# A change to a kernel

A Trainium2 kernel in Tile. Each change is traced through the code before it is run; then its result is given, and at the end why.

## The inputs

From the reference program:

~~~python
D_MODEL = 1024
BATCH = 1
SEQ = 1024
DEPTH = 1
SSM_HEADDIM = 64
SSM_HEADS = 16
SSM_INNER = SSM_HEADS * SSM_HEADDIM
SSM_GROUPS = 2
SSM_HPG = SSM_HEADS // SSM_GROUPS
SSM_STATE = 64
CONV_K = 4
CHUNK = 128
CONV_DIM = SSM_INNER + 2 * SSM_GROUPS * SSM_STATE
ATT_HEADS = 8
ATT_HEADDIM = 128
ATT_INNER = ATT_HEADS * ATT_HEADDIM
Q_BLOCK = 128
N_BRANCHES = 2
EPS = 1e-6
IN_SPLITS = (SSM_INNER, CONV_DIM, SSM_HEADS, ATT_INNER, ATT_INNER, ATT_INNER, ATT_INNER, ATT_HEADS, N_BRANCHES * D_MODEL)
IN_COLS = int(sum(IN_SPLITS))
kernel_name = "hybrid_ssd_fox_gated_block"
_drawn_inputs = setup_inputs
def setup_inputs(seed: int = 0) -> dict:
    key = jax.random.key(seed)
    ks = jax.random.split(key, 20)
    d = D_MODEL
    x = jax.random.normal(ks[0], (BATCH, SEQ, d), jnp.float32)
    c = jax.random.normal(ks[1], (BATCH, d), jnp.float32)
    w_ada = jax.random.normal(ks[2], (d, 3 * d), jnp.float32) * d ** -0.5 * 0.5
    b_ada = jax.random.normal(ks[3], (3 * d,), jnp.float32) * 0.01
    norm_w = 1.0 + 0.05 * jax.random.normal(ks[4], (d,), jnp.float32)
    w_in = jax.random.normal(ks[5], (d, IN_COLS), jnp.float32) * d ** -0.5
    conv_w = jax.random.normal(ks[6], (CONV_K, CONV_DIM), jnp.float32) * 0.5
    conv_b = jax.random.normal(ks[7], (CONV_DIM,), jnp.float32) * 0.02
    dt0 = jnp.exp(jax.random.uniform(ks[8], (SSM_HEADS,), jnp.float32, np.log(1e-3), np.log(1e-1)))
    dt_bias = dt0 + jnp.log(-jnp.expm1(-dt0))
    a_log = jnp.log(jax.random.uniform(ks[9], (SSM_HEADS,), jnp.float32, 1.0, 16.0))
    d_skip = 1.0 + 0.1 * jax.random.normal(ks[10], (SSM_HEADS,), jnp.float32)
    ssm_norm_w = 1.0 + 0.05 * jax.random.normal(ks[11], (SSM_INNER,), jnp.float32)
    b_f = jnp.linspace(1.0, 6.0, ATT_HEADS, dtype=jnp.float32) + 0.1 * jax.random.normal(ks[12], (ATT_HEADS,), jnp.float32)
    b_gate = jax.random.normal(ks[13], (N_BRANCHES * d,), jnp.float32) * 0.01
    w_proj_ssm = jax.random.normal(ks[14], (SSM_INNER, d), jnp.float32) * SSM_INNER ** -0.5
    w_proj_att = jax.random.normal(ks[15], (ATT_INNER, d), jnp.float32) * ATT_INNER ** -0.5
    w_out = jax.random.normal(ks[16], (d, d), jnp.float32) * d ** -0.5
    final_norm_w = 1.0 + 0.05 * jax.random.normal(ks[17], (d,), jnp.float32)
    return {"x": x, "c": c, "w_ada": w_ada, "b_ada": b_ada, "norm_w": norm_w, "w_in": w_in,
            "conv_w": conv_w, "conv_b": conv_b, "dt_bias": dt_bias, "a_log": a_log, "d_skip": d_skip,
            "ssm_norm_w": ssm_norm_w, "b_f": b_f, "b_gate": b_gate, "w_proj_ssm": w_proj_ssm,
            "w_proj_att": w_proj_att, "w_out": w_out, "final_norm_w": final_norm_w}
def setup_inputs(seed=0):
    import zlib
    import numpy as np
    out = dict(_drawn_inputs(seed))
    spreads = {}
    factors = {'b_ada': 8.0,
     'norm_w': 4.486,
     'conv_b': 28.644,
     'd_skip': 200.0,
     'ssm_norm_w': 19.803,
     'b_gate': 32.01}
    for name, (base, spread) in spreads.items():
        noise = np.random.default_rng([zlib.crc32(name.encode()), seed]).standard_normal(out[name].shape)
        drawn = base * np.exp(spread * noise) if base else spread * noise
        out[name] = __import__('jax').numpy.asarray(drawn.astype(out[name].dtype))
    for name, factor in factors.items():
        out[name] = (out[name] * factor).astype(out[name].dtype)
    return out
~~~

## The kernel

This version passes the check below. Parts that the changes do not touch are left out, as marked.

~~~python
from contextlib import ExitStack
import numpy as np
import concourse.bass as bass
import concourse.tile as tile
from concourse import mybir
from concourse.masks import make_identity
F32 = mybir.dt.float32
F32R = mybir.dt.float32r
AF = mybir.ActivationFunctionType
ALU = mybir.AluOpType
PSUM = bass.MemoryType.PSUM
DRAM = bass.MemoryType.DRAM
P = 128
S = 1024
D = 1024
NK = 8
NC = 8
SH = 16
AH = 8
EPS = 1e-6
QSCALE = 128 ** -0.5
BIG = 3.0e38
WU = 560
# ... lines 24 to 31 stand in the diff
PAIRS += [(Z0 + j, Z0 + j + 1) for j in (4, 6)] + [(ZA0 + j, ZA0 + j + 1) for j in (0, 2, 4, 6)]
PAIRS += [(G0 + 12, G0 + 13), (G0 + 14, G0 + 15)]
R_C, R_SHIFT, R_SCALE, R_NW, R_SNW, R_BG, R_CB, R_CW = 0, 8, 16, 24, 32, 40, 56, 66
NROWS = 106
def build(ctx, tc, t):
    nc = tc.nc
    V, A, G, PE, SP = nc.vector, nc.scalar, nc.gpsimd, nc.tensor, nc.sync
    const = ctx.enter_context(tc.tile_pool(name="const", bufs=1))
    wp = ctx.enter_context(tc.tile_pool(name="wp", bufs=1))
    evp = ctx.enter_context(tc.tile_pool(name="evp", bufs=1))
    dram = ctx.enter_context(tc.tile_pool(name="dram", bufs=1, space=DRAM))
    mmp = ctx.enter_context(tc.tile_pool(name="mmp", bufs=3, space=PSUM))
    def f32(ap):
        return ap.bitcast(F32)
    def ev(name):
        return evp.tile([P, 1028], F32, tag="ev", bufs=4, name=name)
    def unit(src, n):
        raw = raw_tile()
        SP.dma_start(out=raw[:, :n], in_=src)
        return split(raw, hi_tile(), lo_tile(), n)
    def raw_tile():
        return wp.tile([P, WU], F32, tag="wr", bufs=4, name="wr")
    def hi_tile():
        return wp.tile([P, WU], F32R, tag="wh", bufs=5, name="wh")
    def lo_tile():
        return wp.tile([P, WU], F32R, tag="wl", bufs=5, name="wl")
    def split(raw, hi, lo, n, eng=G):
        A.copy(out=hi[:, :n], in_=raw[:, :n])
        eng.tensor_tensor(out=lo[:, :n], in0=raw[:, :n], in1=f32(hi[:, :n]), op=ALU.subtract)
        return hi, lo
    def mm_tile():
        return mmp.tile([P, 512], F32, tag="mm", name="mm")
    def c_half(hf, units, xh, xl, ps):
        hs = slice(hf * 512, (hf + 1) * 512)
        for k in range(8):
            hi, lo = units[k // 4]
            cs = slice((k % 4) * P, (k % 4 + 1) * P)
            PE.matmul(ps, lhsT=hi[:, cs], rhs=xh[k][:, hs], start=(k == 0), stop=False)
            PE.matmul(ps, lhsT=hi[:, cs], rhs=xl[k][:, hs], start=False, stop=False)
            PE.matmul(ps, lhsT=lo[:, cs], rhs=xh[k][:, hs], start=False, stop=(k == 7))
    def c_slab(src, slab, xh, xl, evac):
        units = [unit(src[slab, u], 512) for u in range(2)]
        for hf in range(2):
            ps = mm_tile()
            c_half(hf, units, xh, xl, ps)
            evac(slice(hf * 512, (hf + 1) * 512), ps)
    def t_slab(srcs, n, xh, xl, evac, per=None):
        us = [unit(s, 2 * n) for s in srcs]
        per = per or 512 // n
        st = 512 // per
        for tb0 in range(0, 8, per):
            ps = mm_tile()
            for i in range(per):
                ts = slice((tb0 + i) * P, (tb0 + i + 1) * P)
                o = ps[:, i * st:i * st + n]
                for k in range(8):
                    hi, lo = us[k // 2]
                    cs = slice((k % 2) * n, (k % 2 + 1) * n)
                    PE.matmul(o, lhsT=xh[k][:, ts], rhs=hi[:, cs], start=(k == 0), stop=False)
# ... lines 91 to 96 stand in the diff
    V.memset(ones, 1.0)
    tri = const.tile([P, P], F32, name="tri")
    G.affine_select(out=tri, in_=ones, pattern=[[1, P]], channel_multiplier=-1, base=0,
                    compare_op=ALU.is_ge, fill=0.0)
    mhalf = const.tile([P, 8], F32, name="mhalf")
    V.memset(mhalf, -0.5)
    cols = const.tile([P, NROWS], F32, name="cols")
    hb = const.tile([P, 40], F32, name="hb")
    dskip = const.tile([P, 8], F32, name="dskip")
    f_scr = dram.tile([64, P], F32, name="f_scr")
    a_scr = dram.tile([P, P], F32, name="a_scr")
    e_scr = dram.tile([P, P], F32, name="e_scr")
    r_scr = dram.tile([8, P], F32, name="r_scr")
    o_scr = [dram.tile([P, S], F32, name=f"o_scr{h}") for h in range(AH)]
    g_scr = [dram.tile([P, S], F32, name=f"g_scr{j}") for j in range(16)]
# ... lines 112 to 117 stand in the diff
    hctx = ExitStack()
    hpool = hctx.enter_context(tc.tile_pool(name="hpool", bufs=1))
    hh = [hpool.tile([P, S], F32R, name=f"hh{k}") for k in range(NK)]
    hl = [hpool.tile([P, S], F32R, name=f"hl{k}") for k in range(NK)]
    def gate_out(j):
        gt = ev("gt")
        def evac(hs, ps):
            A.activation(out=gt[:, hs], in_=ps, func=AF.Tanh, scale=0.5, bias=cols[:, R_BG + j:R_BG + j + 1])
        return evac, lambda: SP.dma_start(out=g_scr[j], in_=gt[:, :S])
    with tc.tile_pool(name="st", bufs=1, side="right") as st, \
            tc.tile_pool(name="stp", bufs=1, space=PSUM) as stp:
        vrow = st.tile([NROWS, P], F32, name="vrow")
        SP.dma_start(out=vrow, in_=t["vecs"])
        xts, was, uraw = {}, {}, {}
        def load_x(*tbs):
            for tb in tbs:
                xts[tb] = st.tile([P, D], F32, tag="xt", bufs=8, name="xt")
                SP.dma_start(out=xts[tb], in_=t["x"][tb * P:(tb + 1) * P, :])
        def load_ada(g):
            was[g] = st.tile([P, 8, 256], F32, tag="wa", bufs=5, name="wa")
            was["last"] = SP.dma_start(out=was[g], in_=t["w_ada"][g])
        def load_unit(slab, u):
            uraw[slab, u] = raw_tile()
            SP.dma_start(out=uraw[slab, u][:, :512], in_=t["w_c"][slab, u])
# ... lines 142 to 150 left out
        for slab in FIRST:
# ... lines 152 to 154 left out
        SP.dma_start(out=hb, in_=t["heads"].broadcast_to([P, 40]))
        dsb = st.tile([P, 16], F32, name="dsb")
        SP.dma_start(out=dsb, in_=t["d_skip"].broadcast_to([P, 16]))
        vps = stp.tile([P, 512], F32, tag="tp", bufs=1, name="tp")
        PE.transpose(out=vps[:, :NROWS], in_=vrow, identity=ident[:NROWS, :NROWS])
        V.tensor_copy(out=cols, in_=vps[:, :NROWS])
        V.tensor_scalar(out=cols[:, R_CB:NROWS], in0=cols[:, R_CB:NROWS], scalar1=0.5, scalar2=None, op0=ALU.mult)
        V.tensor_scalar(out=cols[:, R_BG:R_BG + 16], in0=cols[:, R_BG:R_BG + 16], scalar1=0.5, scalar2=None,
                        op0=ALU.mult)
        V.tensor_scalar(out=cols[:, R_SCALE:R_SCALE + 8], in0=cols[:, R_SCALE:R_SCALE + 8], scalar1=1.0, scalar2=None,
                        op0=ALU.add)
        tc_ = st.tile([P, 8], F32, name="tc_")
        A.activation(out=tc_, in_=cols[:, 0:8], func=AF.Tanh, scale=0.5)
        V.scalar_tensor_tensor(out=tc_, in0=tc_, scalar=1.0, in1=cols[:, 0:8], op0=ALU.add, op1=ALU.mult)
        V.tensor_scalar(out=cols[:, 0:8], in0=tc_, scalar1=0.5, scalar2=None, op0=ALU.mult)
        dv = dsb.rearrange("p (j two) -> p j two", two=2)
        V.tensor_copy(out=dskip[0:64], in_=dv[0:64, :, 0])
        V.tensor_copy(out=dskip[64:128], in_=dv[64:128, :, 1])
        ss = st.tile([P, 8], F32, name="ss")
        for tb in range(8):
# ... lines 175 to 184 left out
        for i, (slab, hf) in enumerate([(slab, hf) for hf in range(2) for slab in FIRST]):
            ups[slab, hf] = mm_tile() if i < 3 else stp.tile([P, 512], F32, tag="um", bufs=3, name="um")
        uhl = {}
        for u in range(2):
            for slab in FIRST:
                if slab == FIRST[2]:
                    e = evp.tile([P, 1028], F32R, tag="ev", bufs=4, name="e2")
                    hi, lo = e[:, :512], e[:, 512:1024]
                else:
                    hi, lo = hi_tile(), lo_tile()
                uhl.setdefault(slab, []).append(split(uraw[slab, u], hi, lo, 512))
        def ada_cols(k):
            cp = stp.tile([P, 512], F32, tag="cp", bufs=1, name="cp")
            acc = st.tile([P, 256], F32, tag="acc", bufs=2, name="acc")
# ... lines 199 to 207 left out
            a, sh = av[:, k:k + 1], sv[:, k:k + 1]
# ... lines 209 to 230 left out
        for hf in range(2):
# ... lines 232 to 234 left out
        for slab in FIRST:
            evac, store = gate_out(slab - G0)
# ... lines 237 to 243 left out
    def gate_slab(j):
        evac, store = gate_out(j)
        c_slab(t["w_c"], G0 + j, hh, hl, evac)
        store()
    def v_slab(pair, dtf=None):
        vt = []
        def evac(tb, ps):
            per = ps.shape[1]
            g, i = tb // 4, tb % 4
            if i == 0:
                vt.append(ev("vt")[:, :1024].rearrange("p (i c) -> p i c", i=4))
            A.copy(out=vt[g][:, i:i + per, :], in_=ps[:, :, 0:256])
            if dtf is not None:
                V.tensor_copy(out=dtf[:, tb:tb + per, :], in_=ps[:, :, 256:280])
            if i + per == 4:
                SP.dma_start(out=v_scr[pair][g], in_=vt[g])
# ... lines 260 to 264 left out
    with tc.tile_pool(name="pa", bufs=1, side="right") as pa, \
            tc.tile_pool(name="pap", bufs=1, space=PSUM) as pap:
        def dt_chain(dtf, tmp):
            def sl(i):
# ... lines 269 to 292 left out
            ps = pap.tile([P, 512], F32, tag="pp", bufs=5, name="pp")
# ... lines 294 to 299 left out
        def ssm_sums():
# ... lines 301 to 306 left out
            ps = pap.tile([P, 512], F32, tag="pp", bufs=5, name="pp")
# ... lines 308 to 323 left out
            ea = a[:, 512:640]
            A.activation(out=ea, in_=ps[:, 256:384], func=AF.Exp)
            SP.dma_start(out=e_scr, in_=ea)
        tta, ttb = [], []
        def pe_tile():
            return pa.tile([P, 512], F32, tag="pe", bufs=4, name="pe")
        def t_forms(k):
            th1, tl1, th2, tl2 = (pa.tile([P, S], F32R, name=f"t{n}{k}") for n in ("ha", "la", "hb", "lb"))
            b11, b12, b21, b22 = (pe_tile() for _ in range(4))
            lo, hi = slice(0, 512), slice(512, 1024)
            for b, kk, hs, eng in ((b11, k, lo, V), (b12, k, hi, G), (b22, k + 4, hi, G), (b21, k + 4, lo, V)):
                eng.tensor_tensor(out=b, in0=f32(hh[kk][:, hs]), in1=f32(hl[kk][:, hs]), op=ALU.add)
            V.tensor_tensor(out=b11, in0=b12, in1=b11, op=ALU.subtract)
            V.tensor_tensor(out=b12, in0=b22, in1=b12, op=ALU.subtract)
            V.tensor_tensor(out=b22, in0=b22, in1=b11, op=ALU.subtract)
            V.tensor_tensor(out=b21, in0=b21, in1=b22, op=ALU.subtract)
            for b, th, tl, hs, eng in ((b11, th1, tl1, lo, V), (b12, th1, tl1, hi, G), (b22, th2, tl2, hi, V),
                                       (b21, th2, tl2, lo, G)):
                split(b, th[:, hs], tl[:, hs], 512, eng)
            tta.append((th1, tl1))
            ttb.append((th2, tl2))
        banks = []
        def bank():
            banks.append(0)
# ... lines 348 to 407 stand in the diff
                A.activation(out=zt[:, hs], in_=ps, func=AF.Tanh, scale=0.5)
                V.scalar_tensor_tensor(out=zt[:, hs], in0=zt[:, hs], scalar=1.0, in1=ps, op0=ALU.add, op1=ALU.mult)
            return evac, lambda: SP.dma_start(out=scr, in_=zt[:, :S])
        def conv_out(j):
            xp = ev("xp")
            V.memset(xp[:, 0:3], 0.0)
            def evac(hs, ps):
                A.copy(out=xp[:, 3 + hs.start:3 + hs.stop], in_=ps)
            def store():
                v = ev("cv")[:, :S]
                V.tensor_scalar(out=v, in0=xp[:, 0:S], scalar1=cols[:, R_CW + j:R_CW + j + 1],
                                scalar2=cols[:, R_CB + j:R_CB + j + 1], op0=ALU.mult, op1=ALU.add)
                for i in range(1, 4):
                    V.scalar_tensor_tensor(out=v, in0=xp[:, i:i + S], scalar=cols[:, R_CW + 10 * i + j:R_CW + 10 * i + j + 1],
                                           in1=v, op0=ALU.mult, op1=ALU.add)
                A.activation(out=xp[:, :S], in_=v, func=AF.Tanh)
                V.scalar_tensor_tensor(out=v, in0=xp[:, :S], scalar=1.0, in1=v, op0=ALU.add, op1=ALU.mult)
                SP.dma_start(out=x_scr[j], in_=v)
            return evac, store
# ... lines 427 to 432 left out
                return silu_out(za_scr[s - ZA0])
            return gate_out(s - G0)
        tmp = ev("tmp")
        dtf = tmp[:, 0:192].rearrange("p (c n) -> p c n", n=24)
        v_slab(0, dtf)
        for k in range(4):
            t_forms(k)
# ... lines 440 to 450 stand in the diff
            return sdp.tile([P, 512], F32, tag="sp", bufs=4, name="sp")
        def x_in(j, name):
            x = sd.tile([P, S], F32, tag="xs", bufs=4, name=name)
            SP.dma_start(out=x, in_=x_scr[j])
            return x
        ch = sd.tile([P, S], F32R, name="ch")
        cl = sd.tile([P, S], F32R, name="cl")
        bh, bl = (sd.tile([P, S], F32R, tag="m4", bufs=3, name="m4") for _ in range(2))
        for j, hi, lo in ((8, bh, bl), (9, ch, cl)):
            split(x_in(j, "bc"), hi, lo, S, V)
        cb = [sd.tile([P, NC, P], F32, name=f"cb{g}") for g in range(2)]
        bt = sd.tile([P, NC - 1, 2, P], F32R, name="bt")
        for c in range(NC):
            tk = slice(c * P, (c + 1) * P)
            for g in range(2):
                gs = slice(g * 64, (g + 1) * 64)
                cps = sp()
                for i, (x, y) in enumerate(((bh, ch), (bh, cl), (bl, ch))):
                    PE.matmul(cps[:, 0:P], lhsT=x[gs, tk], rhs=y[gs, tk], start=(i == 0), stop=(i == 2))
                V.tensor_tensor(out=cb[g][:, c, :], in0=cps[:, 0:P], in1=tri, op=ALU.mult)
            if c < NC - 1:
                bps = sp()
                PE.transpose(out=bps[:, 0:P], in_=f32(bh[:, tk]), identity=ident)
                PE.transpose(out=bps[:, P:2 * P], in_=f32(bl[:, tk]), identity=ident)
                A.copy(out=bt[:, c], in_=bps[:, 0:256].rearrange("p (i c) -> p i c", i=2))
        def ssd_quad(qd, xs):
# ... lines 477 to 480 left out
            for c in range(NC):
# ... lines 482 to 529 left out
                if c > 0:
                    eb = sd.tile([P, 2, P], F32, tag="eb", bufs=2, name="eb")
# ... lines 532 to 550 left out
        def qk_spill(n, h):
            qt = ev("qt")
            def evac(hs, ps):
                A.activation(out=qt[:, hs], in_=ps, func=AF.Copy, scale=-QSCALE if n == "q" else 1.0)
# ... lines 555 to 558 left out
        for qd in range(4):
            xs = [x_in(j, "xs") for j in (2 * qd, 2 * qd + 1)]
            ssd_quad(qd, xs)
            for i, x in enumerate(xs):
                j = 2 * qd + i
                zt = sd.tile([P, S], F32, tag="zt", bufs=2, name="zt")
                SP.dma_start(out=zt, in_=z_scr[j])
                for hs in (slice(0, 512), slice(512, 1024)):
                    V.tensor_tensor(out=x[:, hs], in0=x[:, hs], in1=zt[:, hs], op=ALU.mult)
                    if j == 0:
                        A.activation(out=sacc[:, hs], in_=x[:, hs], func=AF.Square)
                    else:
                        A.activation(out=zt[:, hs], in_=x[:, hs], func=AF.Square)
                        G.tensor_tensor(out=sacc[:, hs], in0=sacc[:, hs], in1=zt[:, hs], op=ALU.add)
                SP.dma_start(out=u_scr[j], in_=x)
# ... lines 574 to 576 left out
        for tb in range(8):
            PE.matmul(rps[:, 2 * tb:2 * tb + 1], lhsT=sacc[:, tb * P:(tb + 1) * P], rhs=ones[:, 0:1],
                      start=True, stop=True)
        rc = const.tile([P, 8], F32, name="rc")
        V.tensor_scalar(out=rc, in0=rps[:, 0:16].rearrange("p (a two) -> p a two", two=2)[:, :, 0],
                        scalar1=1.0 / 1024, scalar2=4 * EPS, op0=ALU.mult, op1=ALU.add)
        G.tensor_tensor(out=rc, in0=rc, in1=mhalf, op=ALU.pow)
        rtp = sp()
        PE.transpose(out=rtp[0:8, 0:P], in_=rc, identity=ident)
        rr = const.tile([8, P], F32, name="rr")
        V.tensor_copy(out=rr, in_=rtp[0:8, 0:P])
# ... lines 588 to 619 stand in the diff
            qh, ql, kh, kl = (at.tile([P, S], F32R, tag=n, bufs=2, name=n) for n in ("qh", "ql", "kh", "kl"))
            def q_evac(hs, ps):
                A.activation(out=qh[:, hs], in_=ps, func=AF.Copy, scale=-QSCALE)
                V.scalar_tensor_tensor(out=ql[:, hs], in0=ps, scalar=-QSCALE, in1=f32(qh[:, hs]),
                                       op0=ALU.mult, op1=ALU.subtract)
            def k_evac(hs, ps):
                A.copy(out=kh[:, hs], in_=ps)
                V.tensor_tensor(out=kl[:, hs], in0=ps, in1=f32(kh[:, hs]), op=ALU.subtract)
            for n, slab, evac, hi, lo in (("q", Q0 + h, q_evac, qh, ql), ("k", K0 + h, k_evac, kh, kl)):
                if (n, h) in SPILL:
                    qt = ev("qt")
                    SP.dma_start(out=qt[:, :S], in_=qk_scr[n, h])
                    split(qt, hi, lo, S)
                else:
                    c_slab(t["w_c"], slab, hh, hl, evac)
            return qh, ql, kh, kl
        def z_load(h):
            zg = ev("zg")
            SP.dma_start(out=zg[:, :S], in_=za_scr[h])
            return zg
        def v_load(pair):
            vh, vl = [], []
            for g in range(2):
                vt = ev("vt")[:, :1024].rearrange("p (i c) -> p i c", i=4)
                SP.dma_start(out=vt, in_=v_scr[pair][g])
                vh.append(at.tile([P, 4, 256], F32R, tag="vh", bufs=3, name="vh"))
                vl.append(at.tile([P, 4, 256], F32R, tag="vl", bufs=3, name="vl"))
                split(vt, vh[g], vl[g], 4)
            return vh, vl
        def attend(h, q, vhl, zg):
# ... lines 650 to 654 left out
            for qq in (3, 2, 1, 0):
                prs = {}
                for b in (2 * qq + 1, 2 * qq):
# ... lines 658 to 676 left out
                    G.tensor_scalar(out=pr[:, :n], in0=pr[:, :n], scalar1=sm[:, 1:2], scalar2=0.5,
# ... lines 678 to 680 left out
                for jp in range(qq + 1):
# ... lines 682 to 687 left out
                    for kb, b, o in blocks:
                        PE.transpose(out=tp[:, o:o + P], in_=prs[b][:, kb * P:(kb + 1) * P], identity=ident)
                    pth = at.tile([P, 512], F32R, tag="pth", bufs=2, name="pth")
                    ptl = at.tile([P, 512], F32R, tag="ptl", bufs=2, name="ptl")
                    A.copy(out=pth[:, :w], in_=tp[:, :w])
                    V.tensor_tensor(out=ptl[:, :w], in0=tp[:, :w], in1=f32(pth[:, :w]), op=ALU.subtract)
                    for kb in (2 * jp, 2 * jp + 1):
                        d = (kb % 2) * 256
                        o0 = 128 if (last and kb % 2) else 0
                        m = 256 - o0
                        for i, (x, y) in enumerate(((vh, pth), (vl, pth), (vh, ptl))):
                            PE.matmul(pv[:, o0:256], lhsT=x[kb // 4][:, kb % 4, vs], rhs=y[:, d:d + m],
                                      start=(kb == 0 and i == 0), stop=(kb == 2 * qq + 1 and i == 2))
# ... lines 701 to 719 stand in the diff
        return x4p.tile([P, S], dtype, tag="x4", bufs=7, name=name)
# ... lines 721 to 779 stand in the diff
        for sl4 in range(4):
            ccs = slice(sl4 * 256, (sl4 + 1) * 256)
            def evac(tb0, ps):
                for i in range(ps.shape[1]):
                    tb = tb0 + i
                    r = rt[tb]
                    tm = ev("tm")
                    V.tensor_tensor(out=tm[:, 0:256], in0=ps[:, i, 0:256], in1=gb[:, ccs], op=ALU.mult)
                    V.tensor_tensor(out=r[:, ccs], in0=r[:, ccs], in1=tm[:, 0:256], op=ALU.add)
                    if sl4 == 2:
                        A.activation(out=tm[:, 256:1024], in_=r[:, 0:768], func=AF.Square, accum_out=qq[:, tb, 0:1])
                        V.tensor_scalar(out=qq[:, tb, 0:1], in0=qq[:, tb, 0:1], scalar1=1.0 / D, scalar2=EPS,
                                        op0=ALU.mult, op1=ALU.add)
                        G.tensor_tensor(out=r[:, 0:768], in0=r[:, 0:768], in1=fw[:, 0:768], op=ALU.mult)
                    if sl4 == 3:
                        A.activation(out=tm[:, 0:256], in_=r[:, ccs], func=AF.Square, accum_out=qq[:, tb, 1:2])
                        V.tensor_scalar(out=qq[:, tb, 1:2], in0=qq[:, tb, 1:2], scalar1=1.0 / D,
                                        scalar2=qq[:, tb, 0:1], op0=ALU.mult, op1=ALU.add)
                        G.tensor_tensor(out=qq[:, tb, 1:2], in0=qq[:, tb, 1:2], in1=mhalf[:, 0:1], op=ALU.pow)
                        V.tensor_tensor(out=r[:, ccs], in0=r[:, ccs], in1=fw[:, ccs], op=ALU.mult)
                        A.activation(out=r[:, 0:512], in_=r[:, 0:512], func=AF.Copy, scale=qq[:, tb, 1:2])
                        V.tensor_scalar(out=r[:, 512:1024], in0=r[:, 512:1024], scalar1=qq[:, tb, 1:2], scalar2=None,
                                        op0=ALU.mult)
                        SP.dma_start(out=t["out"][tb * P:(tb + 1) * P, :], in_=r)
            t_slab([t["w_o"][sl4, u] for u in range(4)], 256, mh_, ml_, evac, 1 if sl4 == 3 else 2)
    rctx.close()
    finx.close()
# ... lines 807 to 812 stand in the diff
    m = w.shape[1]
    return np.ascontiguousarray(w.reshape(2, 4, 128, m, 4, 256).transpose(4, 0, 2, 1, 3, 5)).reshape(4, 2, 128, 4, 256 * m)
def _t_units(w, c):
    n = w.shape[1] // c
    return np.ascontiguousarray(w.reshape(4, 2, 128, n, c).transpose(3, 0, 2, 1, 4)).reshape(n, 4, 128, 2 * c)
def kernel(**inputs):
    import concourse.bacc as bacc
    from concourse.bass_utils import run_bass_kernel_spmd
    i = {k: np.asarray(v) for k, v in inputs.items()}
    w = i["w_in"]
    wz, wxbc, wdt = w[:, 0:1024], w[:, 1024:2304], w[:, 2304:2320]
    wq, wk, wv, wza = w[:, 2320:3344], w[:, 3344:4368], w[:, 4368:5392], w[:, 5392:6416]
    wf, wg = w[:, 6416:6424], w[:, 6424:8472]
    b_ada = i["b_ada"]
    arrays = {
        "x": np.ascontiguousarray(i["x"].reshape(S, D)),
        "w_ada": _ada_blocks(np.stack([i["w_ada"][:, 1024:2048], i["w_ada"][:, 0:1024]], axis=1)),
        "w_gate": _ada_groups(i["w_ada"][:, 2048:3072].reshape(1024, 1, 1024)),
# ... lines 831 to 838 stand in the diff
                                i["conv_b"].reshape(10, 128), i["conv_w"].reshape(40, 128)], axis=0),
        "heads": np.concatenate([i["dt_bias"], i["b_f"], i["a_log"]]).reshape(1, 40),
        "d_skip": np.ascontiguousarray(i["d_skip"].reshape(1, 16)),
        "b_gate_ada": np.ascontiguousarray(b_ada[2048:3072].reshape(1, 1024)),
        "final_norm_w": np.ascontiguousarray(i["final_norm_w"].reshape(1, 1024)),
    }
    nc = bacc.Bacc("TRN2", target_bir_lowering=False, num_devices=1)
    t = {k: nc.dram_tensor(k, a.shape, mybir.dt.from_np(a.dtype), kind="ExternalInput").ap() for k, a in arrays.items()}
    t["out"] = nc.dram_tensor("out", (S, D), F32, kind="ExternalOutput").ap()
# ... lines 848 to 850 left out
    return r.results[0]["out"].reshape(1, S, D)
~~~

## The check

Each version is built for the chip and then run in the instruction-level simulator with its race detector on. The run must end, and the outputs must be finite and agree with the reference within bounds. A version can fail by a data race, a semaphore race, a deadlock, NaN or inf, wrong values, a read of memory that it has not written, or a refusal by the build. The simulator fills memory that was never written with NaN and refuses most reads of bytes that still belong to an earlier tile. Tile gives a tile its slot at its first write; tiles of one tag take their slots in the order in which the code first writes them, while other ready work may be reordered; a deadlock over slots is found when the kernel is built.

## Change 1, to the kernel above

~~~diff
--- before.py
+++ after.py
@@ -24,8 +24,10 @@
 Z0, XB0, Q0, K0, ZA0, G0 = 0, 8, 18, 26, 34, 42
 FIRST = (G0, G0 + 1, G0 + 2)
 SPILL = (("q", 0), ("k", 0), ("k", 2), ("k", 4), ("q", 7), ("k", 7))
-SB = (3, 4, 3)
+SB = (2, 4, 4)
+GROWS = (3, 6, 9, 12)
 HCLOSE = 6
+UF = (0, 1, 2, 3)
 FILL = [[0], [1, 2], [3, 4, 5], [6, 7, 8]]
 PAIRS = [(G0 + 4, G0 + 5), (XB0 + 8, XB0 + 9), (G0 + 6, G0 + 7), (XB0, XB0 + 1), (Z0, Z0 + 1), (XB0 + 2, XB0 + 3),
          (Z0 + 2, Z0 + 3), (XB0 + 4, XB0 + 5), (G0 + 8, G0 + 9), (XB0 + 6, XB0 + 7), (G0 + 10, G0 + 11)]
@@ -91,6 +93,51 @@
                     PE.matmul(o, lhsT=xh[k][:, ts], rhs=lo[:, cs], start=False, stop=False)
                     PE.matmul(o, lhsT=xl[k][:, ts], rhs=hi[:, cs], start=False, stop=(k == 7))
             evac(tb0, ps.rearrange("p (i c) -> p i c", i=per))
+    def c_pair(wa, wb, forms, evac_a, evac_b, bank, stage, s_raw, s_hi, s_lo):
+        c, lo, hi = slice(0, 512), slice(0, 512), slice(512, 1024)
+        def raw_in(src):
+            r = raw_tile()
+            SP.dma_start(out=r[:, c], in_=src)
+            return r
+        def a_form(raw):
+            return split(raw, hi_tile(), lo_tile(), 512)
+        def s_form(raw):
+            return split(raw, s_hi(), s_lo(), 512)
+        a11, a21, a22 = raw_in(wa[0]), raw_in(wb[0]), raw_in(wb[1])
+        s1 = s_raw()
+        V.tensor_tensor(out=s1[:, c], in0=a21[:, c], in1=a22[:, c], op=ALU.add)
+        a12 = raw_in(wa[1])
+        f1, f4, f2 = a_form(a11), a_form(a22), a_form(a12)
+        V.tensor_tensor(out=a21[:, c], in0=a11[:, c], in1=a21[:, c], op=ALU.subtract)
+        V.tensor_tensor(out=a11[:, c], in0=s1[:, c], in1=a11[:, c], op=ALU.subtract)
+        V.tensor_tensor(out=a12[:, c], in0=a12[:, c], in1=a11[:, c], op=ALU.subtract)
+        f3, f6, f7, f5 = s_form(a12), s_form(a11), a_form(a21), s_form(s1)
+        def prod(f, name):
+            ps = bank()
+            for k, (xh, xl) in enumerate(forms[name]):
+                w = slice(k * P, (k + 1) * P)
+                PE.matmul(ps, lhsT=f[0][:, w], rhs=xh, start=(k == 0), stop=False)
+                PE.matmul(ps, lhsT=f[0][:, w], rhs=xl, start=False, stop=False)
+                PE.matmul(ps, lhsT=f[1][:, w], rhs=xh, start=False, stop=(k == 3))
+            return ps
+        u2, u3 = stage()
+        A.copy(out=u2, in_=prod(f1, "B11"))
+        p4 = prod(f4, "T4")
+        ps = prod(f2, "B21")
+        V.tensor_tensor(out=ps, in0=ps, in1=u2, op=ALU.add)
+        evac_a(lo, ps)
+        p3 = prod(f3, "B22")
+        yield
+        V.tensor_tensor(out=u2, in0=prod(f6, "T2"), in1=u2, op=ALU.add)
+        V.tensor_tensor(out=u3, in0=prod(f7, "T3"), in1=u2, op=ALU.add)
+        V.tensor_tensor(out=p4, in0=p4, in1=u3, op=ALU.add)
+        evac_b(lo, p4)
+        ps = prod(f5, "T1")
+        V.tensor_tensor(out=u2, in0=ps, in1=u2, op=ALU.add)
+        V.tensor_tensor(out=ps, in0=ps, in1=u3, op=ALU.add)
+        evac_b(hi, ps)
+        V.tensor_tensor(out=p3, in0=p3, in1=u2, op=ALU.add)
+        evac_a(hi, p3)
     ident = const.tile([P, P], F32, name="ident")
     make_identity(nc, ident)
     ones = const.tile([P, P], F32, name="ones")
@@ -112,6 +159,10 @@
     z_scr = [dram.tile([P, S], F32, name=f"z_scr{j}") for j in range(8)]
     za_scr = [dram.tile([P, S], F32, name=f"za_scr{j}") for j in range(8)]
     x_scr = [dram.tile([P, S], F32, name=f"x_scr{j}") for j in range(10)]
+    gate_scr = dram.tile([1, D], F32, name="gate_scr")
+    f_forms = [{n: dram.tile([P, w], F32, name=f"{n}{b}_scr{i}") for n, w in
+                (("B1", S), ("B22", 512), ("T4", 512), ("T23", S), ("T1", 512))}
+               for b in "uo" for i in range(4)]
     u_scr = [dram.tile([P, S], F32, name=f"u_scr{j}") for j in range(8)]
     qk_scr = {(n, h): dram.tile([P, S], F32, name=f"{n}_scr{h}") for n, h in SPILL}
     v_scr = [[dram.tile([P, 4, 256], F32, name=f"v_scr{j}_{g}") for g in range(2)] for j in range(4)]
@@ -348,60 +399,29 @@
             if len(banks) % 8 in (1, 2, 3):
                 return mm_tile()
             return pap.tile([P, 512], F32, tag="pp", bufs=5, name="pp")
-        def c_pair(sa, sb, evac_a, evac_b):
-            def raw_in(slab, u):
-                r = raw_tile()
-                SP.dma_start(out=r[:, :512], in_=t["w_c"][slab, u])
-                return r
-            def s_tile(tag, dtype, bufs):
-                return pa.tile([P, 512], dtype, tag=tag, bufs=bufs, name=tag)
-            def a_form(raw):
-                return split(raw, hi_tile(), lo_tile(), 512)
-            def s_form(raw):
-                return split(raw, s_tile("sh", F32R, SB[1]), s_tile("sl", F32R, SB[2]), 512)
-            a11, a21, a22, a12 = raw_in(sa, 0), raw_in(sb, 0), raw_in(sb, 1), raw_in(sa, 1)
-            c = slice(0, 512)
-            s1, s2, s4 = (s_tile("sr", F32, SB[0]) for _ in range(3))
-            V.tensor_tensor(out=s1, in0=a21[:, c], in1=a22[:, c], op=ALU.add)
-            V.tensor_tensor(out=s2, in0=s1, in1=a11[:, c], op=ALU.subtract)
-            V.tensor_tensor(out=a21[:, c], in0=a11[:, c], in1=a21[:, c], op=ALU.subtract)
-            V.tensor_tensor(out=s4, in0=a12[:, c], in1=s2, op=ALU.subtract)
-            f1 = a_form(a11)
-            f6 = s_form(s2)
-            f7 = a_form(a21)
-            f5 = s_form(s1)
-            f4 = a_form(a22)
-            f2 = a_form(a12)
-            f3 = s_form(s4)
-            def prod(f, xs, k0, hf):
-                ps = bank()
-                hs = slice(hf * 512, (hf + 1) * 512)
-                for k in range(4):
-                    w = slice(k * P, (k + 1) * P)
-                    xh, xl = xs[k0 + k]
-                    PE.matmul(ps, lhsT=f[0][:, w], rhs=xh[:, hs], start=(k == 0), stop=False)
-                    PE.matmul(ps, lhsT=f[0][:, w], rhs=xl[:, hs], start=False, stop=False)
-                    PE.matmul(ps, lhsT=f[1][:, w], rhs=xh[:, hs], start=False, stop=(k == 3))
-                return ps
-            h = list(zip(hh, hl))
-            lo, hi = slice(0, 512), slice(512, 1024)
-            x1, u2, u3, u4 = pe_tile(), pe_tile(), pe_tile(), pe_tile()
-            A.copy(out=x1, in_=prod(f1, h, 0, 0))
-            V.tensor_tensor(out=u2, in0=prod(f6, ttb, 0, 1), in1=x1, op=ALU.add)
-            V.tensor_tensor(out=u3, in0=prod(f7, tta, 0, 1), in1=u2, op=ALU.add)
-            ps = prod(f5, tta, 0, 0)
-            V.tensor_tensor(out=u4, in0=ps, in1=u2, op=ALU.add)
-            V.tensor_tensor(out=ps, in0=ps, in1=u3, op=ALU.add)
-            evac_b(hi, ps)
-            ps = prod(f4, ttb, 0, 0)
-            V.tensor_tensor(out=ps, in0=ps, in1=u3, op=ALU.add)
-            evac_b(lo, ps)
-            ps = prod(f2, h, 4, 0)
-            V.tensor_tensor(out=ps, in0=ps, in1=x1, op=ALU.add)
-            evac_a(lo, ps)
-            ps = prod(f3, h, 4, 1)
-            V.tensor_tensor(out=ps, in0=ps, in1=u4, op=ALU.add)
-            evac_a(hi, ps)
+        def s_tile(tag, dtype, bufs):
+            return lambda: pa.tile([P, 512], dtype, tag=tag, bufs=bufs, name=tag)
+        s_rings = s_tile("sr", F32, SB[0]), s_tile("sh", F32R, SB[1]), s_tile("sl", F32R, SB[2])
+        def gate_row(g):
+            acc = pe_tile()
+            row = pe_tile()[0:1]
+            SP.dma_start(out=row[:, 0:256], in_=t["b_gate_ada"][:, g * 256:(g + 1) * 256])
+            for hf in range(2):
+                wa = ev("wga")[:, :1024].rearrange("p (k c) -> p k c", k=4)
+                SP.dma_start(out=wa, in_=t["w_gate"][g, hf])
+                for kk in range(4):
+                    k = hf * 4 + kk
+                    if k == 0:
+                        V.tensor_scalar(out=acc[:, 0:256], in0=wa[:, kk, :], scalar1=cols[:, k:k + 1], scalar2=None,
+                                        op0=ALU.mult)
+                    else:
+                        V.scalar_tensor_tensor(out=acc[:, 0:256], in0=wa[:, kk, :], scalar=cols[:, k:k + 1],
+                                               in1=acc[:, 0:256], op0=ALU.mult, op1=ALU.add)
+            ps = pap.tile([P, 512], F32, tag="pp", bufs=5, name="pp")
+            PE.matmul(ps[0:1, 0:256], lhsT=ones[:, 0:1], rhs=acc[:, 0:256], start=True, stop=True)
+            V.tensor_tensor(out=row[:, 0:256], in0=ps[0:1, 0:256], in1=row[:, 0:256], op=ALU.add)
+            V.tensor_scalar(out=row[:, 0:256], in0=row[:, 0:256], scalar1=0.5, scalar2=None, op0=ALU.mult)
+            SP.dma_start(out=gate_scr[:, g * 256:(g + 1) * 256], in_=row[:, 0:256])
         def silu_out(scr):
             zt = ev("zt")
             def evac(hs, ps):
@@ -440,11 +460,21 @@
         gate_slab(3)
         dt_chain(dtf, tmp)
         ssm_sums()
-        for sa, sb in PAIRS:
+        q0, q1 = slice(0, 512), slice(512, 1024)
+        forms = {"B11": [(hh[k][:, q0], hl[k][:, q0]) for k in range(4)],
+                 "B21": [(hh[k][:, q0], hl[k][:, q0]) for k in range(4, 8)],
+                 "B22": [(hh[k][:, q1], hl[k][:, q1]) for k in range(4, 8)],
+                 "T1": [(h[:, q0], l[:, q0]) for h, l in tta], "T3": [(h[:, q1], l[:, q1]) for h, l in tta],
+                 "T4": [(h[:, q0], l[:, q0]) for h, l in ttb], "T2": [(h[:, q1], l[:, q1]) for h, l in ttb]}
+        for n, (sa, sb) in enumerate(PAIRS):
             (ea, fa), (eb, fb) = slab_out(sa), slab_out(sb)
-            c_pair(sa, sb, ea, eb)
+            for _ in c_pair([t["w_c"][sa, u] for u in range(2)], [t["w_c"][sb, u] for u in range(2)], forms, ea, eb,
+                            bank, lambda: (pe_tile(), pe_tile()), *s_rings):
+                pass
             fa()
             fb()
+            if n in GROWS:
+                gate_row(GROWS.index(n))
     with tc.tile_pool(name="sd", bufs=1, side="right") as sd, \
             tc.tile_pool(name="sdp", bufs=1, space=PSUM) as sdp:
         def sp():
@@ -588,32 +618,74 @@
         SP.dma_start(out=r_scr, in_=rr)
     rctx, finx = ExitStack(), ExitStack()
     m0p = rctx.enter_context(tc.tile_pool(name="m0p", bufs=1, side="right"))
-    uh, ul, m1 = [], [], []
-    def u_load():
-        fp = finx.enter_context(tc.tile_pool(name="fin", bufs=1))
-        def finl(name, dtype=F32):
-            return fp.tile([P, S], dtype, tag="finl", bufs=16, name=name)
-        rb = ev("rb")[:, :S]
-        SP.dma_start(out=rb, in_=r_scr.rearrange("(o c) l -> o (c l)", o=1).broadcast_to([P, S]))
-        for j in range(8):
-            uh.append(finl("uh", F32R))
-            ul.append(finl("ul", F32R))
-            nw = cols[:, R_SNW + j:R_SNW + j + 1]
-            ut = ev("ut")
-            SP.dma_start(out=ut[:, :S], in_=u_scr[j])
-            for hs in (slice(0, 512), slice(512, 1024)):
-                (G if j % 2 else V).tensor_tensor(out=ut[:, hs], in0=ut[:, hs], in1=rb[:, hs], op=ALU.mult)
-                A.activation(out=uh[j][:, hs], in_=ut[:, hs], func=AF.Copy, scale=nw)
-                V.scalar_tensor_tensor(out=ul[j][:, hs], in0=ut[:, hs], scalar=nw, in1=f32(uh[j][:, hs]),
-                                       op0=ALU.mult, op1=ALU.subtract)
-        return finl
-    def ssm_proj(j, m):
-        gt = ev("gt")
-        SP.dma_start(out=gt[:, :S], in_=g_scr[j])
-        def evac(hs, ps):
-            V.scalar_tensor_tensor(out=m[:, hs], in0=gt[:, hs], scalar=1.0, in1=ps, op0=ALU.add, op1=ALU.mult)
-        c_slab(t["w_ps"], j, uh, ul, evac)
-        m1.append(m)
+    m1 = []
+    def make_forms(i, scr, out, rb=None):
+        lo, hi = slice(0, 512), slice(512, 1024)
+        e0, e1 = ev("e0")[:, :S], ev("e1")[:, :S]
+        for n, e in enumerate((e0, e1)):
+            SP.dma_start(out=e, in_=scr[2 * i + n])
+            if rb is not None:
+                nw = cols[:, R_SNW + 2 * i + n:R_SNW + 2 * i + n + 1]
+                V.scalar_tensor_tensor(out=e, in0=e, scalar=nw, in1=rb, op0=ALU.mult, op1=ALU.mult)
+                SP.dma_start(out=out["B1"][:, n * 512:(n + 1) * 512], in_=e[:, lo])
+        if rb is not None:
+            SP.dma_start(out=out["B22"], in_=e1[:, hi])
+        tt = ev("tt")[:, :S]
+        G.tensor_tensor(out=tt[:, hi], in0=e1[:, hi], in1=e0[:, hi], op=ALU.subtract)
+        G.tensor_tensor(out=e0[:, hi], in0=e0[:, hi], in1=e0[:, lo], op=ALU.subtract)
+        G.tensor_tensor(out=tt[:, lo], in0=e1[:, hi], in1=e0[:, hi], op=ALU.subtract)
+        G.tensor_tensor(out=e1[:, lo], in0=e1[:, lo], in1=tt[:, lo], op=ALU.subtract)
+        SP.dma_start(out=out["T23"], in_=tt)
+        SP.dma_start(out=out["T1"], in_=e0[:, hi])
+        SP.dma_start(out=out["T4"], in_=e1[:, lo])
+    def load_left(scr, new, raw):
+        forms = {n: [] for n in ("B11", "B21", "T4", "B22", "T1", "T2", "T3")}
+        lo, hi = slice(0, 512), slice(512, 1024)
+        for names in (("B11", "B21"), ("T4", "B22")):
+            for i in range(4):
+                r = raw()[:, :S]
+                if names[0] == "B11":
+                    if "B1" in scr[i]:
+                        SP.dma_start(out=r, in_=scr[i]["B1"])
+                    else:
+                        SP.dma_start(out=r[:, lo], in_=o_scr[2 * i][:, lo])
+                        SP.dma_start(out=r[:, hi], in_=o_scr[2 * i + 1][:, lo])
+                else:
+                    SP.dma_start(out=r[:, lo], in_=scr[i]["T4"])
+                    SP.dma_start(out=r[:, hi], in_=scr[i]["B22"] if "B22" in scr[i] else o_scr[2 * i + 1][:, hi])
+                h, l = split(r, new("fh", F32R), new("fl", F32R), S, (V, G)[i % 2])
+                for n, q in zip(names, (lo, hi)):
+                    forms[n].append((h[:, q], l[:, q]))
+        return forms
+    def load_right(scr, forms, new, raw):
+        lo, hi = slice(0, 512), slice(512, 1024)
+        for i in range(4):
+            r = raw()[:, :S]
+            SP.dma_start(out=r, in_=scr[i]["T23"])
+            h, l = split(r, new("fh", F32R), new("fl", F32R), S, (V, G)[i % 2])
+            forms["T2"].append((h[:, lo], l[:, lo]))
+            forms["T3"].append((h[:, hi], l[:, hi]))
+        for i in range(2):
+            r = raw()[:, :S]
+            for n, q in enumerate((lo, hi)):
+                SP.dma_start(out=r[:, q], in_=scr[2 * i + n]["T1"])
+            h, l = split(r, new("fh", F32R), new("fl", F32R), S, (V, G)[i % 2])
+            forms["T1"] += [(h[:, lo], l[:, lo]), (h[:, hi], l[:, hi])]
+    def proj_pair(w, p, forms, gate0, out, bank):
+        gts = []
+        for n in range(2):
+            gts.append(ev("gt"))
+            SP.dma_start(out=gts[n][:, :S], in_=g_scr[gate0 + 2 * p + n])
+        st = ev("stage")
+        evs = [lambda hs, ps, n=n: out(2 * p + n, hs, gts[n][:, hs], ps) for n in range(2)]
+        return c_pair([w[2 * p, u] for u in range(2)], [w[2 * p + 1, u] for u in range(2)], forms, evs[0], evs[1],
+                      bank, lambda: (st[:, 0:512], st[:, 512:1024]), raw_tile, hi_tile, lo_tile)
+    def ssm_out(j, hs, g, ps):
+        V.scalar_tensor_tensor(out=m1_tile(j)[:, hs], in0=g, scalar=1.0, in1=ps, op0=ALU.add, op1=ALU.mult)
+    def m1_tile(j):
+        if len(m1) <= j:
+            m1.append(x4(f"m{j}") if j else m0p.tile([P, S], F32, tag="m0", bufs=1, name="m0"))
+        return m1[j]
     with tc.tile_pool(name="at", bufs=1, side="right") as at, \
             tc.tile_pool(name="atp", bufs=1, space=PSUM) as atp:
         def qk_slab(h):
@@ -701,19 +773,30 @@
                 o = zg[:, qq * 256:(qq + 1) * 256]
                 V.tensor_tensor(out=o, in0=pv[:, :256], in1=o, op=ALU.mult)
             SP.dma_start(out=o_scr[h], in_=zg[:, :S])
+        rb = m0p.tile([P, S], F32, tag="m0", bufs=1, name="rb")
+        SP.dma_start(out=rb, in_=r_scr.rearrange("(o c) l -> o (c l)", o=1).broadcast_to([P, S]))
+        u_forms, o_forms = f_forms[0:4], [{n: f[n] for n in ("T4", "T23", "T1")} for f in f_forms[4:8]]
         qkt = qk_slab(0)
         vv = v_load(0)
         for h in range(AH):
             if h == HCLOSE:
                 hctx.close()
-                finl = u_load()
+                fp = finx.enter_context(tc.tile_pool(name="fin", bufs=1))
+                def finl(name, dtype=F32):
+                    return fp.tile([P, S], dtype, tag="finl", bufs=16, name=name)
+                fu = load_left(u_forms, finl, lambda: ev("raw"))
             zg = z_load(h)
             attend(h, qkt, vv, zg)
             if h < AH - 1:
                 if h % 2:
                     vv = v_load((h + 1) // 2)
                 qkt = qk_slab(h + 1)
-        ssm_proj(0, m0p.tile([P, S], F32, name="m0"))
+            if h in UF:
+                make_forms(UF.index(h), u_scr, u_forms[UF.index(h)], rb)
+            if h in (1, 3, 5):
+                make_forms(h // 2, o_scr, o_forms[h // 2])
+        first = proj_pair(t["w_ps"], 0, fu, 0, ssm_out, mm_tile)
+        next(first)
     x4p = rctx.enter_context(tc.tile_pool(name="x4p", bufs=1, side="right"))
     frp = rctx.enter_context(tc.tile_pool(name="frp", bufs=1, side="right"))
     def x4(name, dtype=F32):
@@ -721,59 +804,40 @@
     def finr(name, dtype=F32):
         return frp.tile([P, S], dtype, tag="finr", bufs=15, name=name)
     with tc.tile_pool(name="finp", bufs=1, space=PSUM) as fpp:
-        oh, ol = [], []
-        def o_load(h):
-            of = ev("of")
-            SP.dma_start(out=of[:, :S], in_=o_scr[h])
-            new = finr if h < 7 else finl
-            oh.append(new("oh", F32R))
-            ol.append(new("ol", F32R))
-            split(of[:, :S], oh[h], ol[h], S, V if h == 7 else G)
-        for j in range(1, 8):
-            ssm_proj(j, x4(f"m{j}"))
-            o_load(j - 1)
-        o_load(7)
-        gacc = ev("gacc")
-        for g in range(4):
-            gc = slice(g * 256, (g + 1) * 256)
-            for hf in range(2):
-                wa = ev("wga")[:, :1024].rearrange("p (k c) -> p k c", k=4)
-                SP.dma_start(out=wa, in_=t["w_gate"][g, hf])
-                for kk in range(4):
-                    k = hf * 4 + kk
-                    if k == 0:
-                        V.tensor_scalar(out=gacc[:, gc], in0=wa[:, kk, :], scalar1=cols[:, k:k + 1], scalar2=None,
-                                        op0=ALU.mult)
-                    else:
-                        V.scalar_tensor_tensor(out=gacc[:, gc], in0=wa[:, kk, :], scalar=cols[:, k:k + 1],
-                                               in1=gacc[:, gc], op0=ALU.mult, op1=ALU.add)
-        gb = finr("gb")
-        gbias = ev("gbias")
-        SP.dma_start(out=gbias[:, :D], in_=t["b_gate_ada"].broadcast_to([P, D]))
-        for hf in range(2):
-            hs = slice(hf * 512, (hf + 1) * 512)
-            gps = fpp.tile([P, 512], F32, tag="gps", bufs=1, name="gps")
-            PE.matmul(gps, lhsT=ones, rhs=gacc[:, hs], start=True, stop=True)
-            V.tensor_tensor(out=gb[:, hs], in0=gps, in1=gbias[:, hs], op=ALU.add)
-        V.tensor_scalar(out=gb, in0=gb, scalar1=0.5, scalar2=None, op0=ALU.mult)
-        fw = finl("fw")
-        SP.dma_start(out=fw, in_=t["final_norm_w"].broadcast_to([P, D]))
+        banks = []
+        def bank():
+            banks.append(0)
+            if len(banks) % 8 in (1, 2, 3):
+                return mm_tile()
+            return fpp.tile([P, 512], F32, tag="pp", bufs=5, name="pp")
+        load_right(u_forms, fu, finr, lambda: finr("raw"))
+        for _ in first:
+            pass
+        make_forms(3, o_scr, o_forms[3])
+        for p in range(1, 4):
+            for _ in proj_pair(t["w_ps"], p, fu, 0, ssm_out, bank):
+                pass
+        fo = load_left(o_forms, finl, lambda: finr("raw"))
+        load_right(o_forms, fo, finr, lambda: finr("raw"))
+        def att_out(j, hs, g, ps):
+            V.scalar_tensor_tensor(out=g, in0=g, scalar=1.0, in1=ps, op0=ALU.add, op1=ALU.mult)
+            G.tensor_tensor(out=m1[j][:, hs], in0=g, in1=m1[j][:, hs], op=ALU.add)
+        for p in range(4):
+            for _ in proj_pair(t["w_pa"], p, fo, 8, att_out, bank):
+                pass
         mh_, ml_ = [], []
         for j in range(8):
-            gt = ev("gt")
-            SP.dma_start(out=gt[:, :S], in_=g_scr[8 + j])
-            new = x4 if j in (4, 5) else finl
-            hi, lo = new("mgh", F32R), new("mgl", F32R)
-            def evac(hs, ps):
-                V.scalar_tensor_tensor(out=gt[:, hs], in0=gt[:, hs], scalar=1.0, in1=ps, op0=ALU.add, op1=ALU.mult)
-                (G if j < 6 else V).tensor_tensor(out=gt[:, hs], in0=gt[:, hs], in1=m1[j][:, hs], op=ALU.add)
-                split(gt[:, hs], hi[:, hs], lo[:, hs], 512, V)
-            c_slab(t["w_pa"], j, oh, ol, evac)
+            hi, lo = finl("mgh", F32R), finl("mgl", F32R)
+            split(m1[j], hi, lo, S, V if j >= 6 else G)
             mh_.append(hi)
             ml_.append(lo)
+        gb = finr("gb")
+        SP.dma_start(out=gb, in_=gate_scr.broadcast_to([P, D]))
+        fw = finr("fw")
+        SP.dma_start(out=fw, in_=t["final_norm_w"].broadcast_to([P, D]))
         rt = []
         for tb in range(8):
-            r = (finr if tb else finl)("rt")
+            r = finr("rt")
             SP.dma_start(out=r, in_=t["x"][tb * P:(tb + 1) * P, :])
             rt.append(r)
         qq = const.tile([P, 8, 2], F32, name="qq")
@@ -807,6 +871,8 @@
 def _c_units(w):
     n = w.shape[1] // 128
     return np.ascontiguousarray(w.reshape(2, 4, 128, n, 128).transpose(3, 0, 2, 1, 4)).reshape(n, 2, 128, 512)
+def _even_odd(w):
+    return w.reshape(4, 2, 128, -1).transpose(1, 0, 2, 3).reshape(w.shape)
 def _ada_blocks(w):
     return np.ascontiguousarray(w.reshape(8, 128, 2, 8, 128).transpose(3, 1, 0, 2, 4)).reshape(8, 128, 8, 256)
 def _ada_groups(w):
@@ -831,8 +897,8 @@
         "w_c": _c_units(np.concatenate([wz, wxbc, wq, wk, wza, wg], axis=1)),
         "w_v0": _t_units(np.concatenate([wv[:, 0:256], wdt, wf], axis=1), 280)[0],
         "w_v": _t_units(wv[:, 256:1024], 256),
-        "w_ps": _c_units(i["w_proj_ssm"]),
-        "w_pa": _c_units(i["w_proj_att"]),
+        "w_ps": _c_units(_even_odd(i["w_proj_ssm"])),
+        "w_pa": _c_units(_even_odd(i["w_proj_att"])),
         "w_o": _t_units(i["w_out"], 256),
         "vecs": np.concatenate([i["c"].reshape(8, 128), b_ada[0:2048].reshape(16, 128), i["norm_w"].reshape(8, 128),
                                 i["ssm_norm_w"].reshape(8, 128), i["b_gate"].reshape(16, 128),
~~~

### Trace

1. Hunks in diff order.
 - Constants: `SB` becomes (2, 4, 4); `GROWS` and `UF` are new.
 - `c_pair` becomes a shared generator with one `yield`, working in place on raw tiles (tags `wr`, `wh`, `wl`).
 - DRAM: `gate_scr` and eight `f_forms` dicts.
 - `pa` pool: old `c_pair` removed; `s_rings` and `gate_row` added (tags `pe`, `ev`, `pp`).
 - Pair loop: `forms` dict, and `gate_row` after pairs 3, 6, 9, 12.
 - `u_load` and `ssm_proj` replaced by `make_forms`, `load_left`, `load_right`, `proj_pair`, `ssm_out`, `m1_tile`.
 - Head loop: `rb` in tag `m0`, forms built per head, first projection pair started.
 - Final phase: pairs for both projections, tags `finr`, `finl`, `x4`, `pp`.
 - Host: `_even_odd` reorders `w_ps` and `w_pa`.

2. Algebra of `c_pair`. s1 = a21+a22. Then a21 := a11−a21, a11 := s1−a11 (old s2), a12 := a12−a11 (old s4). `f1`, `f4`, `f2` are split before the overwrites, and Tile tracks the write-after-read. Old code: u2 = f6·T2+x1, u3 = f7·T3+u2, b_hi = f5·T1+u3, b_lo = f4·T4+u3, a_lo = f2·B21+x1, a_hi = f3·B22+f5·T1+u2. New code: `u2` starts as B11's product; `prod(f6, "T2")`, `prod(f7, "T3")`, `p4 + u3`, T1 into `u2` before `ps + u3`, then `p3 + u2`. All four quarters agree.

3. Do the form names match their bytes? `t_forms` puts T1|T3 in `tta` and T4|T2 in `ttb`. The dict takes T1 at `q0` and T3 at `q1` of `tta`, T4 at `q0` and T2 at `q1` of `ttb`. Same halves as the removed calls.

4. Raw slots in `proj_pair`: `s_raw` is `raw_tile`, so five tiles (a11, a21, a22, s1, a12) share four `wr` slots. Can a12 get one? A read of a11 needs a12, through `in1=a11`. A strict ring would give a12 the slot of a11 and lock. Is it a ring? In the passing final phase `gacc` stays live while eight `wga` tiles pass through the four `ev` slots; a ring would have locked there. Slots therefore come from a free set. a22's readers are the s1 add and the split `f4`, neither of which needs a12, and `f4` comes before `f2` in the `wh` order. a12 gets a22's slot.

5. `wh`/`wl` in `proj_pair`: seven tiles f1, f4, f2, f3, f6, f7, f5 over five slots. f7 waits for f1 (product B11), f5 for f4 (product T4). Those are the first two products and need only the earlier splits. On the next pair f1 and f4 wait for the previous pair's products B21 and B22, so the chain runs forward. In the `pa` phase four `wh` tiles per pair fit five, three `sh`/`sl` fit four, one `sr` fits two.

6. PSUM. `first` uses only `mm_tile`, three banks: B11 is copied out, p4 held, B21 evacuated, B22 takes a freed bank as p3. At the yield two are held. T2, T3 and T1 use the third in turn, with p4 freed after T3. In the other phases the bank choice alternates between `mm` (3) and `pp` (5); at most two long-held tiles sit in either. `finp` now takes five banks beside three, eight in all. Each read has one PSUM input, any other being in SBUF, such as `u2`, `u3` or a gate. The elementwise GpSimd work in `make_forms` and `att_out` touches SBUF only, as the Trainium skill's PSUM page demands.

7. `gate_row`. `PAIRS` has 11+6+2 = 19 entries, so indices 3, 6, 9, 12 all occur and all four 256-column pieces of `gate_scr` are written before `gb` reads them. The ones-column matmul sums `acc` over partitions into row 0; bias, then 0.5: the old arithmetic. `acc` and `row` use two of four `pe` slots; only 256 columns are written and read. `cols[:, 0:8]` was finished long before. `gate_scr.broadcast_to` is called on a tile itself; tiles already take `rearrange`, as in `dsb.rearrange`, so this looks legal though no printed line proves that method.

8. `make_forms`. e0 is even block 2i, e1 odd block 2i+1. tt[hi] = B22−B12 = T3; e0[hi] = B12−B11 = T1; tt[lo] = B22−T1 = T2; e1[lo] = B21−T2 = T4. `T23` stores T2 then T3, and `load_right` reads them so. `B1` is sent from the low halves and `B22` from e1's high half; the DMA of e1[:, lo] comes before its overwrite in code, so a tracked write-after-read orders it. For o, the dict omits `B1` and `B22`, so `load_left` takes o_scr[2i] and [2i+1] low halves and o_scr[2i+1] high. `_even_odd` puts blocks 0, 2, 4, 6 in unit 0 and 1, 3, 5, 7 in unit 1, matching k order. The unused B1/B22 o tiles are never written and never read.

9. Who writes before the first read? u forms are made at h = 0..3, read at h = 6. o forms 0, 1, 2 are made after heads 1, 3, 5; form 3 after head 7 and before `load_left(o_forms...)`. `hctx.close()` at 6 is safe because q7 and k7 are in `SPILL`. `rb` and m0 share one `m0` slot: `rb`'s last reader is at h = 3, m0's first write is the B21 evacuation of `first`. The u scaling e·nw·rb equals the removed product.

10. `ev` slots: `make_forms` needs e0, e1, tt together, three of four; the remaining holder (a head's `zg`, a spill or `vt`) does not depend on later `ev` tiles. `proj_pair` needs two gates and a stage, three. Between `next(first)` and its resumption only `load_right` runs, using `finr`, so the live stage blocks nobody; `make_forms(3...)` waits until `first` ends.

11. `finl`: fu left is 8+8 = 16 tiles, exactly 16 slots; fo left then waits for the ssm products, and mgh/mgl 16 wait for fo. `finr`: 12 lasting tiles plus raw temporaries in 15; each raw is released by its own split. While fo-left raws stream through three spare slots, they wait only for ssm products already ahead. Then fo right takes fu right's slots. gb, fw and eight rt make 10. `x4` serves m1..m7, seven of seven. Sizes of these pools do not grow; `sr`+`sh`+`sl` stays ten tiles.

12. Generator and closures: `m1_tile(0)` does not call `x4`, which is defined only later; the slab 1 evacuations fall after the yield. The `at` and `atp` pools close while `first` is suspended, but its tiles are in `wp`, `evp`, `mmp`, `m0p` and `fin`. Append order in `m1` is 0, 1, 2, … since evac_a(lo) precedes evac_b.

13. Precision: the projections now use the subtractive scheme with hi/lo splits and fp32 staging, already used for `w_c` slabs; operands are normalised per token, so cancellation should cost a few rounding units.

14. Weighing: no certain fault appears. The riskiest new access is a12's write as fifth `wr` tile over four slots, closed by `f1, f4, f2 = a_form(a11), a_form(a22), a_form(a12)`, which releases a22 without a12. Residual risk is in slot pressure and unseen attention lines. The forecast is a pass.

Verdict before the run: it passes the check (chance of passing: 83 in 100).

### Result

The version passed the check.

## Why change 1 passed

A near version deadlocked:

~~~text
DeadlockException: Deadlock detected!
Tile wr_10765 (needed by I-10766, InstTensorTensor from kernel.py::108) is waiting for a slot of tag 'wr' (without tag= or offset=, a tile's tag is its name) of pool 'wp' (bufs=4); all of that tag's slots are held by wr_10757, wr_10759, wr_10761, wr_10763.
Tile gt_10954 (needed by I-10955, InstDMACopy from kernel.py::676) is waiting for a slot of tag 'ev' of pool 'evp' (bufs=4); all of that tag's slots are held by gt_10752, gt_10754, gt_10952, stage_10756.
[cut]
~~~

From that version to this one:

~~~diff
--- before.py
+++ after.py
@@ -104,8 +104,9 @@
         def s_form(raw):
             return split(raw, s_hi(), s_lo(), 512)
-        a11, a21, a22, a12 = raw_in(wa[0]), raw_in(wb[0]), raw_in(wb[1]), raw_in(wa[1])
+        a11, a21, a22 = raw_in(wa[0]), raw_in(wb[0]), raw_in(wb[1])
         s1 = s_raw()
         V.tensor_tensor(out=s1[:, c], in0=a21[:, c], in1=a22[:, c], op=ALU.add)
-        f1, f2, f4 = a_form(a11), a_form(a12), a_form(a22)
+        a12 = raw_in(wa[1])
+        f1, f4, f2 = a_form(a11), a_form(a22), a_form(a12)
         V.tensor_tensor(out=a21[:, c], in0=a11[:, c], in1=a21[:, c], op=ALU.subtract)
         V.tensor_tensor(out=a11[:, c], in0=s1[:, c], in1=a11[:, c], op=ALU.subtract)
@@ -122,8 +123,9 @@
         u2, u3 = stage()
         A.copy(out=u2, in_=prod(f1, "B11"))
+        p4 = prod(f4, "T4")
         ps = prod(f2, "B21")
         V.tensor_tensor(out=ps, in0=ps, in1=u2, op=ALU.add)
         evac_a(lo, ps)
-        p4, p3 = prod(f4, "T4"), prod(f3, "B22")
+        p3 = prod(f3, "B22")
         yield
         V.tensor_tensor(out=u2, in0=prod(f6, "T2"), in1=u2, op=ALU.add)
@@ -792,5 +794,5 @@
             if h in UF:
                 make_forms(UF.index(h), u_scr, u_forms[UF.index(h)], rb)
-            if h % 2:
+            if h in (1, 3, 5):
                 make_forms(h // 2, o_scr, o_forms[h // 2])
         first = proj_pair(t["w_ps"], 0, fu, 0, ssm_out, mm_tile)
@@ -812,4 +814,5 @@
         for _ in first:
             pass
+        make_forms(3, o_scr, o_forms[3])
         for p in range(1, 4):
             for _ in proj_pair(t["w_ps"], p, fu, 0, ssm_out, bank):
~~~

The tightest place is `proj_pair`, where `s_raw` is `raw_tile`. The a11, a21, a22, s1 and a12 tiles then share tag `wr`, which has `bufs=4`.

The near version loaded all four raws first, so s1 was the fifth tile. Its message shows this: `wr_10765`, needed by an InstTensorTensor (by its printed position, the s1 add), waits while four `wr` tiles hold every slot. No holder could be released. The add itself still had to read a21 and a22, a11's subtraction reads s1, and a12's subtraction reads the a11 made from s1. The `ev` wait is likely a consequence: two gates and a stage, probably the stuck pair's, plus one later gate fill that tag.

Here s1 takes the fourth slot before `a12 = raw_in(wa[1])`. In `f1, f4, f2 = a_form(a11), a_form(a22), a_form(a12)`, f4 comes before f2. The last reads of a22 (the s1 add and f4's split) therefore need no a12, and a22's slot passes to a12. Had f2 stayed before f4, f4's first write in tag `wh` would follow f2's, which needs a12 (that mix was not run).

The deciding rule, slot at first write and first writes of a tag in code order, comes from the check's text.

On a chip. No chip run of this version is shown, and a pass in the simulator leaves that open.

The trace in hindsight. Step 4 decided it: it counted five tiles on four slots, rejected the ring reading and found a22 as the slot that frees. Step 5's `wh` order supports it.

Step 13 is false where it says "operands are normalised per token". Only the u forms are scaled by `rb`; `make_forms(h // 2, o_scr, o_forms[h // 2])` passes no `rb`, and o is `pv` times the gate. Its "a few rounding units" was a guess, though the pass shows the error within bounds for these inputs.

Step 10 rested partly on the left-out attention lines. The pass settles its `ev` doubt and step 7's doubt about `broadcast_to` on a DRAM tile. The other counts recount correctly: 19 pairs, 16 `finl` tiles, 12 lasting `finr` tiles, eight banks.

To carry over. When a helper's temporary is moved onto the tag of its inputs, list that tag's tiles in first-write order against `bufs`, and for each tile beyond the count name a holder whose last reads do not depend on it, directly or through another tag's first-write order.
